# A change to a kernel

A Trainium2 kernel in raw Bass. Each change is traced through the code before it is run; then its result is given, and at the end why.

## The inputs

From the reference program:

~~~python
D_MODEL = 1024
BATCH = 1
SEQ = 512
DEPTH = 2
HEAD_DIM = 64
ROPE_THETA = 10000.0
NORM_EPS = 1e-6
BLOCK = 128
A_HEADS = 6
IDX_HEADS = 8
IDX_DIM = 64
TOPK_MAX = 256
B_GROUPS = ((128, 1), (512, 4), (2048, 16))
B_HEADS_PER_GROUP = 4
B_HEADS = B_HEADS_PER_GROUP * len(B_GROUPS)
C_HEADS = 8
C_KV_HEADS = 2
C_WINDOW = 128
N_BRANCHES = 3
D_FF = 4 * D_MODEL
IN_WIDTHS = (A_HEADS * HEAD_DIM, HEAD_DIM, HEAD_DIM,
             IDX_HEADS * IDX_DIM, IDX_DIM, IDX_HEADS,
             B_HEADS * HEAD_DIM, B_HEADS * HEAD_DIM, B_HEADS * HEAD_DIM,
             C_HEADS * HEAD_DIM, C_KV_HEADS * HEAD_DIM, C_KV_HEADS * HEAD_DIM,
             N_BRANCHES * D_MODEL)
IN_WIDTH = sum(IN_WIDTHS)
SB_HEADS = 4
MLA_HEADS = 4
RWKV_HEADS = 8
SB_WIDTH = SB_HEADS * HEAD_DIM
MLA_WIDTH = MLA_HEADS * HEAD_DIM
RWKV_WIDTH = RWKV_HEADS * HEAD_DIM
MIX_WIDTH = SB_WIDTH + MLA_WIDTH + RWKV_WIDTH
MLA_Q_LORA = 192
MLA_KV_LORA = 128
MLA_NOPE_DIM = 64
MLA_ROPE_DIM = 32
def setup_inputs(seed=0):
    out = dict(first_inputs(seed))
    for name, value in second_inputs(seed + 1).items():
        if name != "x":
            out[name + "_2"] = value
    return out
def setup_inputs(seed=0):
    import zlib
    import numpy as np
    out = dict(_drawn_inputs(seed))
    spreads = {}
    factors = {'idx_k_norm': 3.262,
     'sinks': 8.0,
     'mla_q_norm_2': 8.0,
     'mla_kv_norm_2': 8.0,
     'rwkv_w2_2': 3.809,
     'rwkv_a0_2': 6.695,
     'rwkv_gn_g_2': 8.0,
     'rwkv_gn_b_2': 8.0,
     'ffn_conv_b_2': 8.0}
    for name, (base, spread) in spreads.items():
        noise = np.random.default_rng([zlib.crc32(name.encode()), seed]).standard_normal(out[name].shape)
        drawn = base * np.exp(spread * noise) if base else spread * noise
        out[name] = __import__('jax').numpy.asarray(drawn.astype(out[name].dtype))
    for name, factor in factors.items():
        out[name] = (out[name] * factor).astype(out[name].dtype)
    return out
~~~

## The kernel

This version passes the check below. Parts that the changes do not touch are left out, as marked.

~~~python
from contextlib import ExitStack
import numpy as np
import concourse.bass as bass
from concourse import mybir
F32 = mybir.dt.float32
F32R = mybir.dt.float32r
I32 = mybir.dt.int32
ALU = mybir.AluOpType
ACT = mybir.ActivationFunctionType
AX_X = mybir.AxisListType.X
P = 128
L = 512
D = 1024
DC = D // P
TB = L // P
DEPTH = 2
HD = 64
# ... lines 18 to 24 left out
T_IK, T_AQ, T_AK, T_IQ, T_BQ, T_BK, T_CQ, T_CK = 0, 1, 4, 5, 9, 15, 21, 25
N_QK = 27
# ... lines 27 to 34 left out
S1_V = N_PROJ1
# ... lines 36 to 40 left out
P1_ATTN, P1_MLP, P1_IK, P1_SINK, P1_FINAL, P1_NSINK = 0, 8, 16, 17, 25, 40
# ... lines 42 to 45 left out
SB_HEADS, MLA_HEADS = 4, 4
Q_LORA, NOPE, RD = 192, 64, 32
QW = NOPE + RD
PAIRS, CH = 4, 64
# ... lines 50 to 70 left out
    def up(self, instruction, by=1):
        instruction.then_inc(self.sem, by)
        self.n += by
        return self.sem, self.base + self.n
class Banks:
    def __init__(self, start=0, count=8):
        self.fills, self.at, self.next, self.count = [start] * 8, {}, 0, count
    def plan(self, name):
        b = self.next
        self.next = (b + 1) % self.count
        self.fills[b] += 1
        self.at[name] = (b, self.fills[b], 0)
    def plan_body(self, names, times):
        at = []
        before = list(self.fills)
# ... lines 86 to 94 left out
def build(nc, d, debug=False, stop=None):
    ctx = ExitStack()
    with ctx:
# ... lines 98 to 110 left out
        prm = place("prm", 8896, 200)
        small = place("small", 9096, 64)
        ctx.enter_context(nc.sbuf_tensor("fence", [P, ROOM], F32))
        ps = ctx.enter_context(nc.psum_tensor("ps", [P, 8, L], F32))
        SHARED = ("rope_arg", "rope_sin", "squared", "root", "normed", "o_kept", "h_ready", "mixed", "w_hi", "w_lo",
                  "sq_used", "u_hi", "u_lo", "m_hi", "ahead", "ln_out", "spread", "turned", "part_hi", "part_lo", "next_hi",
                  "next_lo", "kept_prm", "u_lo_dve")
# ... lines 118 to 124 stand in the diff
        for turn, names in enumerate((SHARED + EVEN, SHARED + ODD)):
            sems = []
            own = [sem(f"{n}_{turn}") for n in ("act_own", "dve_own", "loaded")]
            sets.append((sems, [sem(f"bank{b}_full_{turn}") for b in range(8)], [sem(f"bank{b}_read_{turn}") for b in range(8)],
                         [sem(f"raw{i}_landed_{turn}") for i in range(4)], {n: sem(f"{n}_{turn}") for n in names}, *own))
        stored = sem("stored")
        sems, full, read, landed, S, act_own, dve_own, loaded = sets[0]
        def close_block():
            nonlocal sems, full, read, landed, S, act_own, dve_own, loaded
            nums = [x.num for x in sems]
            assert sorted(nums) == list(range(min(nums), max(nums) + 1))
            sems, full, read, landed, S, act_own, dve_own, loaded = sets[1 if sems is sets[0][0] else 0]
# ... lines 137 to 139 left out
        blk = cst[:, C1_BLK:C1_BLK + P]
        causal = cst[:, C1_CAUSAL:C1_CAUSAL + P]
        u_hi, u_lo = place("u_hi", 9160, DC, L, dt=F32R), place("u_lo", 13256, DC, L, dt=F32R)
        qk = place("qk", 34488, N_QK, L)
        av, bv = place("av", 48312, TB, HD), place("bv", 48568, TB, 12 * HD)
        cv, iw = place("cv", 51640, TB, 2 * HD), place("iw", 52152, TB, IDX_HEADS)
        cos, sin = place("cos", 52184, L)[:, :], place("sin", 52696, L)[:, :]
        four = place("four", 17352, 4, L)
        swp, ikn, iksq = four[:, 0:2, :], four[:, 2, :], four[:, 3, :]
        rstd = place("rstd", 19400, L)[:, :]
# ... lines 150 to 154 left out
        def weight_room(tag, at, raws, width=2048, split_at=None):
# ... lines 156 to 163 left out
        def fetch_ahead(sy, raw, w, k, width):
            for j in range(2):
                sy.dma_start(raw[:, j, 0:width], w[bass.ds(layer, 1), k + j, :, 0:width].rearrange("a p c -> p (a c)"))\
                  .then_inc(S["ahead"], 16)
            sy.wait_ge(S["ahead"], 32)
# ... lines 169 to 172 left out
        def come_ahead(sy):
            for j in range(2):
                sy.sem_inc(landed[j], 16)
        def bank_to_fill(pe, jobs, name, it=None):
            b, n, per = jobs.at[name]
            if per:
                pe.wait_ge(read[b], it * per + (n - 1))
            elif n > 1:
                pe.wait_ge(read[b], n - 1)
            return b
        def bank_filled(eng, jobs, name, it=None):
# ... lines 184 to 186 left out
        def read_of(jobs, name, it=None):
# ... lines 188 to 220 left out
        def token_inverse(dve, jobs, name, own, roots=1, eps=1e-6):
            b = bank_filled(dve, jobs, name)
            nc.vector.tensor_scalar(token_cols, ps[:, b, 0:2 * TB:2], 1.0 / D, eps, ALU.mult, ALU.add).then_inc(read[b], 1)
            dve.wait_ge(S["root"], roots)
            dve.wait_ge(*own.up(nc.vector.reciprocal(token_cols, token_cols)))
            nc.vector.tensor_copy(flat[:, :, :], token_cols.unsqueeze(2).to_broadcast([P, TB, P])).then_inc(S["spread"], 1)
# ... lines 227 to 241 left out
        def split_normed(act):
            for c in range(DC):
                act.wait_ge(S["normed"], c + 1)
                nc.scalar.activation(u_hi[:, c, :], normed[:, c, :], ACT.Copy).then_inc(S["u_hi"], 1)
        def low_part(eng, ops, c, done):
            eng.wait_ge(S["u_hi"], c + 1)
            ops.tensor_tensor(u_lo[:, c, :], normed[:, c, :], u_hi[:, c, :].bitcast(F32), ALU.subtract).then_inc(done, 1)
        def wait_low(pe, c):
            pe.wait_ge(S["u_lo_dve" if c % 2 else "u_lo"], c // 2 + 1)
        def norm_root(act, jobs, name, r):
            act.wait_ge(*read_of(jobs, name))
            nc.scalar.activation(r, r, ACT.Sqrt).then_inc(S["root"], 1)
# ... lines 254 to 258 left out
        def norm_apply(dve, gain, r, x, dst=None, lo=False):
            for c in range(DC):
                if c >= 4 and dst is None:
                    dve.wait_ge(S["u_lo"], c - 3)
# ... lines 263 to 269 left out
        def split_u_hi(act, x):
            for c in range(DC):
                act.wait_ge(S["normed"], c + 1)
                nc.scalar.activation(u_hi[:, c, :], x[:, c % 4, :], ACT.Copy).then_inc(S["u_hi"], 1)
        def lo_chunk(eng, x, c):
            eng.wait_ge(S["u_hi"], c + 1)
            eng.tensor_tensor(u_lo[:, c, :], x[:, c % 4, :], u_hi[:, c, :].bitcast(F32), ALU.subtract).then_inc(S["u_lo"], 1)
# ... lines 277 to 287 left out
        def product3(out, w_hi, w_lo, x_hi, x_lo, start, stop):
            nc.tensor.matmul(out, w_hi, x_hi, start=start, stop=False)
            nc.tensor.matmul(out, w_hi, x_lo, start=False, stop=False)
            return nc.tensor.matmul(out, w_lo, x_hi, start=False, stop=stop)
        def arriving(pe, tiles):
            for c in range(DC):
                pe.wait_ge(S["u_hi"], c + 1)
                for out, w_hi, w_lo in tiles:
                    nc.tensor.matmul(out, w_hi[:, c, :], u_hi[:, c, :], start=(c == 0), stop=False)
                    nc.tensor.matmul(out, w_lo[:, c, :], u_hi[:, c, :], start=False, stop=False)
                wait_low(pe, c)
                ms = [nc.tensor.matmul(out, w_hi[:, c, :], u_lo[:, c, :], start=False, stop=(c == DC - 1)) for out, w_hi, w_lo in tiles]
            return ms
        def dense_tile(pe, jobs, name, W, k, half, first_wait=None, it=None, x=None, first=0):
            b = bank_to_fill(pe, jobs, name, it)
            x_hi, x_lo = (u_hi, u_lo) if x is None else x
            w_hi, w_lo = (w[:, k % 2, 0:2048].rearrange("p (k c) -> p k c", c=256)[:, :, half * P:(half + 1) * P]
                          for w in W[1:])
            for c in range(DC):
                if first_wait is not None:
                    pe.wait_ge(first_wait, c + 1 + first)
# ... lines 309 to 327 stand in the diff
            nc.vector.tensor_tensor(WA_lo[:, i, :], WA_raw[:, i, :], WA_hi[:, i, :].bitcast(F32), ALU.subtract)\
              .then_inc(S["next_lo"], 1)
        SLABS2 = (10, 2, 3, 6, 7, 4, 5, 8, 9, 0, 1)
        WP_raw, WP_lo = place("raw_p", 17352, 3, 2048), place("w_lo_p", 17352, 3, 2048, dt=F32R)
        WP_hi = place("w_hi_p", 23496, 2, 2048, dt=F32R)
        SWAP_TO, SWAP_AT = 256 - RD, P + 64
        NORM_GAIN, NORM_SHIFT = 48, 56
        def fetch_next2(sy, layer, room):
            sy.wait_ge(S["kept_prm"], 1)
            sy.dma_start(prm[:, 0:N_P2], d["prm2"][layer:layer + 1].rearrange("a p c -> p (a c)")).then_inc(S["ahead"], 16)
            sy.wait_ge(*room)
            for i in range(AHEAD):
                to = WP_raw[:, i, :].rearrange("p (k c) -> p k c", c=256)
                cols = lambda k, at, n: (d["w2"][layer:layer + 1, k, :, 0:2048]
                                         .rearrange("a p (k c) -> p (a k) c", c=256)[:, :, at:at + n])
                if SLABS2[i] == T2_CQ // 2:
                    sy.dma_start(to[:, :, 0:SWAP_TO], cols(T2_CQ // 2, 0, SWAP_TO)).then_inc(S["ahead"], 16)
                    sy.dma_start(to[:, :, SWAP_TO:256], cols(T2_KRS // 2, SWAP_AT, RD)).then_inc(S["ahead"], 16)
                else:
                    sy.dma_start(to, cols(SLABS2[i], 0, 256)).then_inc(S["ahead"], 16)
        def next_hi2(act, i):
            act.wait_ge(S["ahead"], 16 * (AHEAD + 2))
# ... lines 350 to 356 left out
        jobs = Banks()
        jobs.plan("sum")
        with nc.Block() as block:
            @block.sync
            def _(sy):
                sy.dma_start(swp[:, 0, :].bitcast(I32), d["pos"]).then_inc(landed[0], 16)
                sy.dma_start(cst[:, 0:C1_ID], d["cst1"][:, 0:C1_ID]).then_inc(landed[0], 16)
                for c in range(DC):
                    sy.dma_start(h[:, c, :], d["x"][c]).then_inc(loaded, 16)
                sy.dma_start(cst[:, C1_ID:C1_CAUSAL], d["cst1"][:, C1_ID:C1_CAUSAL]).then_inc(landed[1], 16)
                fetch_next(sy, 0)
                sy.dma_start(cst[:, C1_CAUSAL:N_C1], d["cst1"][:, C1_CAUSAL:N_C1]).then_inc(landed[2], 16)
                sy.wait_ge(landed[2], 16)
            @block.tensor
            def _(pe, jobs=jobs):
                b = bank_to_fill(pe, jobs, "sum")
                pe.wait_ge(landed[1], 16)
# ... lines 374 to 379 left out
            def _(dve, jobs=jobs):
                own = Signal(dve_own)
                dve.wait_ge(landed[0], 32)
# ... lines 383 to 390 left out
                for dst, quarter in ((sin, 0.0), (cos, 0.25)):
# ... lines 392 to 401 left out
                    t = own.up(nc.vector.scalar_tensor_tensor(dst, iksq, -c3, dst, ALU.mult, ALU.add))
# ... lines 403 to 407 left out
                for i in range(AHEAD):
                    next_lo(dve, i)
                token_inverse(dve, jobs, "sum", own)
# ... lines 411 to 413 left out
            def _(act, jobs=jobs):
# ... lines 415 to 419 left out
                for c in range(DC):
                    nc.scalar.activation(squares8[:, c, :], h[:, c, :], ACT.Square).then_inc(S["squared"], 1)
                wave(1, cos)
                for i in range(AHEAD):
                    next_hi(act, i)
                token_root(act, jobs, "sum")
# ... lines 426 to 454 stand in the diff
                    pe.wait_ge(S["w_lo"], i - AHEAD + 1)
                elif i >= FULL_LO:
# ... lines 457 to 464 stand in the diff
            def split_a_lo(eng, i, done):
                eng.wait_ge(S["w_hi"], i + 1)
                eng.tensor_tensor(WA_lo[:, i % 4, :], WA_raw[:, i % 4, :], WA_hi[:, i % 3, :].bitcast(F32), ALU.subtract)\
                   .then_inc(done, 1)
            with nc.Block() as block:
                @block.sync
                def _(sy, jobs=jobs):
                    come_ahead(sy)
                    for i, k in list(enumerate(SLABS))[AHEAD:]:
# ... lines 474 to 480 stand in the diff
                        bs = [bank_to_fill(pe, jobs, ("t", t)) for t in ts]
                        tiles = [(ps[:, b, :], *(w.rearrange("p (k c) -> p k c", c=256)[:, :, t % 2 * P:(t % 2 + 1) * P]
                                                 for w in (WA_hi[:, i % 3, :], WA_lo[:, i % 4, :]))) for b, t in zip(bs, ts)]
                        if ts[0] == 0:
                            ms = arriving(pe, tiles)
                        else:
                            out, w_hi, w_lo = tiles[0]
                            ms = [product3(out, w_hi[:, c, :], w_lo[:, c, :], u_hi[:, c, :], u_lo[:, c, :], c == 0, c == DC - 1)
                                  for c in range(DC)][-1:]
# ... lines 490 to 504 stand in the diff
                        for e in range(2):
                            bank = bank_to_fill(pe, jobs, ("index", b, 2 * hp + e))
                            r = slice(HD * e, HD * e + HD)
# ... lines 508 to 530 stand in the diff
                    split_normed(act)
                    for i in range(AHEAD, FULL_LO):
                        split_a_hi(act, jobs, i)
                    def swap(i, src):
                        if i >= 2:
                            act.wait_ge(S["roped"], i - 1)
                        for q in range(4):
                            o = q ^ 1
                            nc.scalar.activation(halves[32 * q:32 * q + 32, i % 2, :], src[32 * o:32 * o + 32, :],
                                                 ACT.Copy).then_inc(S["swapped"], 1)
                    def index(b, hp):
                        for e in range(2):
                            bank = bank_filled(act, jobs, ("index", b, 2 * hp + e))
                            i = IDX_HEADS * (b - 1) + 2 * hp + e
                            if i >= 2:
                                act.wait_ge(S["iscored"], i - 1)
                            nc.scalar.activation(rel[:, e, 0:(b + 1) * P], ps[:, bank, 0:(b + 1) * P], ACT.Relu,
                                                 scale=HD ** -0.5).then_inc(read[bank], 1)
# ... lines 549 to 554 stand in the diff
                                    nc.scalar.activation(bv[:, tb, 256:768], ps[:, b, :], ACT.Copy).then_inc(read[b], 1)
                                else:
                                    at = 256
                                    nc.scalar.activation(bv[:, tb, 0:256], ps[:, b, 0:256], ACT.Copy)
                                    nc.scalar.activation(av[:, tb, :], ps[:, b, at:at + HD], ACT.Copy)
# ... lines 560 to 571 stand in the diff
                                    nc.scalar.activation(iksq, ikn, ACT.Square).then_inc(S["ik_squared"], 1)
# ... lines 573 to 581 stand in the diff
                                if n - 1 in INDEX_AT:
                                    index(*INDEX[INDEX_AT.index(n - 1)])
                            split_a_hi(act, jobs, i + 3)
                @block.gpsimd
                def _(pool):
                    for c in range(0, DC, 2):
                        low_part(pool, nc.gpsimd, c, S["u_lo"])
                    for i in range(FULL_LO, len(SLABS)):
                        split_a_lo(nc.gpsimd, i, S["slab_lo"])
                @block.vector
                def _(dve, jobs=jobs):
                    own = Signal(dve_own)
                    apply_and_low(dve, P1_ATTN)
                    for i in range(AHEAD, FULL_LO):
                        split_a_lo(nc.vector, i, S["w_lo"])
                    b = bank_filled(dve, jobs, ("t", 0))
                    nc.vector.tensor_copy(ikn, ps[:, b, :]).then_inc(read[b], 1)
                    def rope(i, t, src, done):
                        dve.wait_ge(S["swapped"], 4 * (i + 1))
# ... lines 601 to 608 stand in the diff
                    def index(b, hp):
                        w = (b + 1) * P
                        for e in range(2):
                            hd = 2 * hp + e
                            i = IDX_HEADS * (b - 1) + hd
                            dve.wait_ge(*read_of(jobs, ("index", b, hd)))
                            if i == 0:
                                for tb in range(TB):
                                    dve.wait_ge(*read_of(jobs, ("v", 0, tb)))
                            if hd == 0:
                                nc.vector.tensor_scalar(score[:, b - 1, 0:w], rel[:, e, 0:w], iw[:, b, hd:hd + 1], None,
                                                        ALU.mult).then_inc(S["iscored"], 1)
                            else:
                                dve.wait_ge(S["iscored"], i)
                                nc.vector.scalar_tensor_tensor(score[:, b - 1, 0:w], rel[:, e, 0:w], iw[:, b, hd:hd + 1],
                                                               score[:, b - 1, 0:w], ALU.mult, ALU.add).then_inc(S["iscored"], 1)
                        if hp == IDX_HEADS // 2 - 1:
                            dve.wait_ge(S["iscored"], IDX_HEADS * b)
                            dve.wait_ge(*own.up(nc.vector.tensor_tensor(score[:, b - 1, b * P:w], score[:, b - 1, b * P:w],
                                                                        causal, ALU.add)))
                    def topk():
                        for b in range(1, TB):
                            row = score[:, b - 1, 0:(b + 1) * P]
                            for _ in range(TOPK // 8):
                                yield b
                                dve.wait_ge(*own.up(nc.vector.max(out=small[:, 32:40], in_=row)))
                                dve.wait_ge(*own.up(nc.vector.match_replace(out=row, in_to_replace=small[:, 32:40],
                                                                            in_values=row, imm_value=TAKEN)))
                            dve.wait_ge(*own.up(nc.vector.tensor_scalar(row, row, TAKEN / 2, NEG, ALU.is_gt, ALU.mult)))
                    picks = topk()
                    row = next(picks)
                    rope_bank(0, 1)
                    b = bank_filled(dve, jobs, "ik_sum")
# ... lines 642 to 648 stand in the diff
                    rope(1, T_IK, ikn, (dve_own, 1, own.n))
                    for n, t in enumerate(TILES):
                        if n < 2:
                            continue
                        rope_bank(n, t)
                        if n - 1 in INDEX_AT:
                            index(*INDEX[INDEX_AT.index(n - 1)])
                        for _ in range(2 + n % 2):
                            if row is not None and n - 1 >= INDEX_AT[row * IDX_HEADS // 2 - 1]:
                                row = next(picks, None)
                    while row is not None:
                        row = next(picks, None)
            close_block()
            b_units = [("B", j, r) for r in range(TB) for j in range(B_GROUP_HEADS // 2)]
            c_units = [("C", j, b) for b in range(TB) for j in range(C_HEADS // 2)]
            a_units = [("A", j, b) for b in range(TB) for j in range(A_HEADS // 2)]
# ... lines 665 to 704 left out
            with nc.Block() as block:
# ... lines 706 to 713 left out
                def _(pe, jobs=jobs):
                    def logits(k):
                        br, j, b = units[k]
                        w = unit_width(units[k])
                        for part in range(2 if br == "B" else 1):
                            for e in range(2):
                                bank = bank_to_fill(pe, jobs, ("logits", k, part, e))
                                r = half(e)
                                if br == "A":
                                    nc.tensor.matmul(ps[:, bank, 0:w], qk[r, T_AQ + j, b * P:(b + 1) * P],
                                                     qk[r, T_AK, 0:w], start=True, stop=True).then_inc(full[bank], 1)
# ... lines 725 to 731 left out
                                else:
                                    for g in (1, 2):
                                        rows = slice(b, L, TB)
# ... lines 735 to 738 left out
                    def turn(k):
                        x, w = exps(k)
                        n = w // P
                        for part, cs in enumerate(turned(k)):
                            if k in BY_DVE:
                                pe.wait_ge(S["scaled_dve"], 2 * BY_DVE.index(k) + 1 + cs[-1] // n)
# ... lines 745 to 755 left out
                    def values(k):
                        br, j, b = units[k]
                        n = unit_width(units[k]) // P
                        for part in range(len(turned(k))):
                            pe.wait_ge(*read_of(jobs, ("pt", k, part)))
                        bank = bank_to_fill(pe, jobs, ("o", k))
                        for c in range(n):
                            for e in range(2):
                                hd = 2 * j + e
                                if br == "A":
                                    v = av[:, c, :]
                                elif br == "C":
                                    v = cv[:, b + 1 - n + c, hd // 4 * HD:(hd // 4 + 1) * HD]
                                elif c < 4:
                                    v = bv[:, c, hd * HD:(hd + 1) * HD]
                                else:
                                    v = bv[:, b, (4 * (c - 3) + hd) * HD:(4 * (c - 3) + hd + 1) * HD]
                                m = nc.tensor.matmul(ps[half(e), bank, 0:P], v, pt[:, k % 2, (e * n + c) * P:(e * n + c + 1) * P],
                                                     start=(c == 0), stop=(c == n - 1), skip_group_check=True)
                        m.then_inc(full[bank], 1)
# ... lines 776 to 792 left out
                def _(act, jobs=jobs):
                    for s0, s1, s2, s3, s4 in steps():
# ... lines 795 to 808 left out
                        if s2 == len(units) - 4:
                            act.wait_ge(S["ahead"], 32)
# ... lines 811 to 830 left out
                def _(dve, jobs=jobs):
                    own = Signal(dve_own)
                    dve.wait_ge(*own.up(nc.vector.tensor_scalar(prm[:, P1_NSINK:P1_NSINK + C_HEADS],
                                                                prm[:, P1_SINK:P1_SINK + C_HEADS], -1.0, None, ALU.mult)))
                    for s0, s1, s2, s3, s4 in steps():
                        if s0 is not None:
# ... lines 837 to 863 left out
                            elif br == "C":
                                sink = slice(2 * j, 2 * j + 2)
                                dve.wait_ge(*own.up(nc.vector.tensor_tensor(mn, part0, prm[:, P1_NSINK:P1_NSINK + C_HEADS][:, sink],
# ... lines 867 to 900 left out
            m_hi, m_lo = place("m_hi", 26568, DC, L, dt=F32R), place("m_lo", 30664, DC, L, dt=F32R)
# ... lines 902 to 912 left out
            with nc.Block() as block:
                @block.sync
                def _(sy, jobs=jobs):
                    def fetch(k, j):
                        sy.dma_start(WC[0][:, j, :], d["w1"][bass.ds(layer, 1), bass.ds(k, 1)].rearrange("a b p c -> p (a b c)"))\
                          .then_inc(landed[j], 16)
# ... lines 919 to 960 left out
                def _(act, jobs=jobs):
                    act.wait_ge(landed[0], 16)
                    nc.scalar.activation(WC[1][:, 0, FIRST:SLOT], WC[0][:, 0, FIRST:SLOT], ACT.Copy).then_inc(S["w_hi"], 1)
                    act.wait_ge(landed[1], 16)
                    split_w_hi(act, WC, 1, 2, SLOT)
                    with act.Fori(0, DC // 2) as it:
                        for q in range(2):
                            act.wait_ge(S["gated"], it * 2 + (q + 1))
                            for j in range(3):
                                b = bank_filled(act, jobs, ("gate", q, j), it)
                                nc.scalar.activation(gate[:, j, :], ps[:, b, :], ACT.Sigmoid).then_inc(read[b], 1)
                                if j == 1:
                                    act.wait_ge(landed[0], it * 32 + 16 * (q + 2))
                                    split_w_hi(act, WC, 0, None, SLOT)
                            act.wait_ge(S["gated"], it * 2 + (q + 2))
                            nc.scalar.activation(m_hi[:, bass.ds(it * 2 + q, 1), :].rearrange("p a c -> p (a c)"), gtmp[:, 0, :],
                                                 ACT.Copy).then_inc(S["m_hi"], 1)
                            act.wait_ge(landed[1], it * 32 + 16 * (q + 2))
# ... lines 979 to 986 left out
                    for k in range(2, N_WO):
                        act.wait_ge(landed[k % 2], 16 * ((N_MERGE + k) // 2 + 1))
# ... lines 989 to 993 left out
                    act.wait_ge(S["ahead"], 16 * AHEAD)
# ... lines 995 to 1002 left out
                def _(dve, jobs=jobs):
                    dve.sem_inc(S["gated"], 1)
                    dve.sem_inc(S["m_lo"], 1)
# ... lines 1006 to 1009 left out
                    with dve.Fori(0, DC // 2) as it:
                        for q in range(2):
                            for j in range(3):
# ... lines 1013 to 1017 left out
                                if j == 0:
                                    dve.wait_ge(S["m_lo"], it * 2 + (q + 1))
# ... lines 1020 to 1025 left out
                            nc.vector.tensor_tensor(gtmp[:, 0, :], gtmp[:, 0, :], gtmp[:, 2, :], ALU.add).then_inc(S["gated"], 1)
# ... lines 1027 to 1029 left out
                            nc.vector.tensor_tensor(m_lo[:, t, :].rearrange("p a c -> p (a c)"), gtmp[:, 0, :],
                                                    m_hi[:, t, :].rearrange("p a c -> p (a c)").bitcast(F32), ALU.subtract)\
                              .then_inc(S["m_lo"], 1)
# ... lines 1033 to 1053 left out
            def row(t):
# ... lines 1055 to 1060 left out
            with nc.Block() as block:
                @block.sync
                def _(sy, jobs=jobs):
                    def fetch(k, j):
                        sy.dma_start(WF[0][:, j, :], d["w1"][bass.ds(layer, 1), bass.ds(k, 1), :, 0:2048]
                                     .rearrange("a b p c -> p (a b c)")).then_inc(landed[j], 16)
# ... lines 1067 to 1078 left out
                    else:
                        for c in (slice(0, C1_ID), slice(C2_CAUSAL, C2_SIN)):
                            sy.dma_start(cst[:, c], d["cst2"][:, c]).then_inc(loaded, 16)
                        for to, frm in ((slice(0, 96), slice(0, 96)), (slice(96, P), slice(64, 96))):
                            sy.dma_start(cst[to, C2_SIN:N_C2], d["cst2"][frm, C2_SIN:N_C2]).then_inc(loaded, 16)
# ... lines 1084 to 1096 left out
                            dense_tile(pe, jobs, ("up", t), WF, t // 2, t % 2, it=hf)
# ... lines 1098 to 1144 left out
                def _(act, jobs=jobs):
                    act.sem_inc(S["w_hi"], AHEAD)
                    for hf in range(2):
                        def split(k):
                            if AHEAD * (hf == 0) <= k < NS:
                                act.wait_ge(landed[k % 2], hf * (8 * NS) + 16 * (k // 2 + 1))
# ... lines 1151 to 1156 left out
                        for t in range(HF):
# ... lines 1158 to 1161 left out
                            nc.scalar.activation(hid_hi[:, row(t), :], hid[:, t % 2, :], ACT.Copy).then_inc(S["m_hi"], 1)
# ... lines 1163 to 1174 left out
                def _(pool):
                    pool.sem_inc(S["w_lo"], AHEAD)
# ... lines 1177 to 1183 left out
                    if layer == DEPTH - 1:
# ... lines 1185 to 1190 left out
                        nc.gpsimd.tensor_copy(i4[HD:P, :, 0, :], i4[HD:P, :, 1, :]).then_inc(S["k_ready"], 1)
# ... lines 1192 to 1243 left out
        before = place("before", 15304, PAIRS, L)[:, :, :]
# ... lines 1245 to 1252 left out
        def shifted_low(eng, ops, c, done):
            eng.wait_ge(S["ln_out"], c + 1)
            ops.tensor_tensor(u_lo[:, c, :], h[:, c, :], u_hi[:, c, :].bitcast(F32), ALU.subtract).then_inc(done, 1)
        for layer in range(DEPTH):
            SLABS = SLABS2
            TILES = [2 * k + half for k in SLABS for half in range(2) if 2 * k + half != T2_KRS]
            AT = {t: n for n, t in enumerate(TILES)}
            HALF = SLABS.index(T2_KRS // 2)
            of_slab = lambda i: [n for n, t in enumerate(TILES) if t // 2 == SLABS[i]]
# ... lines 1262 to 1281 left out
            def slab_ready(pe, i):
                if i == HALF + 1:
                    pe.wait_ge(S["slab_lo_dve"], 1)
                elif i >= AHEAD:
                    pe.wait_ge(S["slab_lo"], i - 1 - (i > HALF + 1))
            with nc.Block() as block:
                @block.sync
                def _(sy, jobs=jobs):
                    come_ahead(sy)
                    for i, k in list(enumerate((*SLABS, S2_V)))[AHEAD:]:
# ... lines 1292 to 1294 left out
                        sy.dma_start(WP_raw[:, i % 3, :],
                                     d["w2"][bass.ds(layer, 1), k, :, 0:2048].rearrange("a p c -> p (a c)"))\
                          .then_inc(landed[i % 3], 16)
# ... lines 1298 to 1300 left out
                        if i == 3:
                            sy.dma_start(mla_w[:, :], d["w2"][bass.ds(layer, 1), S2_MLA, :, 0:2048].rearrange("a p c -> p (a c)"))\
                              .then_inc(landed[3], 16)
                    sy.wait_ge(landed[3], 16)
                @block.tensor
                def _(pe, jobs=jobs):
                    for n, t in enumerate(TILES):
# ... lines 1308 to 1322 left out
                        if n == SUM_AT[0]:
                            b = bank_to_fill(pe, jobs, "cq_sum")
                            pe.wait_ge(S["mla_squared"], 2)
# ... lines 1326 to 1328 left out
                        if n == SUM_AT[1]:
                            b = bank_to_fill(pe, jobs, "ckv_sum")
                            pe.wait_ge(S["mla_squared"], 3)
# ... lines 1332 to 1342 left out
                        if n in KK_AT:
# ... lines 1344 to 1346 left out
                            nc.tensor.matmul(ps[:, b, :], blk, alpha[:, p, :], start=True, stop=True).then_inc(full[b], 1)
# ... lines 1348 to 1350 left out
                    for tb in range(TB):
                        b = bank_to_fill(pe, jobs, ("v", tb))
                        for c in range(DC):
                            tok = slice(tb * P, (tb + 1) * P)
# ... lines 1355 to 1366 left out
                    act.sem_inc(S["w_hi"], AHEAD)
# ... lines 1368 to 1846 left out
            def chain_pe(pe, jobs, c, what):
# ... lines 1848 to 1864 left out
                tok = slice(c * CH, (c + 1) * CH)
# ... lines 1866 to 1878 left out
            def front_pe(pe, jobs, g, what):
# ... lines 1880 to 1882 left out
                for j in range(2 * PAIRS):
                    c, p = 2 * g + j // PAIRS, j % PAIRS
                    tok = slice(c * CH, (c + 1) * CH)
# ... lines 1886 to 2346 left out
                            dense_tile(pe, jobs, ("up", j), W2, j, 1, it=it)
# ... lines 2348 to 2351 left out
                        dense_tile(pe, jobs, ("up", f"t{j}"), W2, j, 1)
# ... lines 2353 to 2585 left out
def _first_weights(w_in, w_a, w_b, w_c, w_o, w_up, w_down):
    o = W_OFF
    r = lambda name, n, at=0: list(range(o[name] + at, o[name] + at + n))
    qk = (r("ik", 64) * 2 + r("aq", 384) + r("ak", 64) * 2 + r("iq", 512) + r("bq", 768) + r("bk", 768) + r("cq", 512)
# ... lines 2590 to 2627 left out
def _second_weights(w_in, w_uq, w_ukv, w2, a2, g2, w_o, w_up, w_down):
# ... lines 2629 to 2637 left out
    swapped = [QW * hd + c for hd in range(MLA_HEADS) for c in r(0, NOPE) + r(NOPE + RD // 2, RD // 2) + r(NOPE, RD // 2)]
# ... lines 2639 to 2674 left out
def layout(x):
# ... lines 2676 to 2683 left out
    prm = np.zeros((DEPTH, P, N_P1), np.float32)
    for l in range(DEPTH):
        prm[l, :, P1_ATTN:P1_ATTN + 8] = _columns(f("attn_norm")[l])
        prm[l, :, P1_MLP:P1_MLP + 8] = _columns(f("mlp_norm")[l])
        prm[l, :, P1_IK] = np.tile(f("idx_k_norm")[l], 2)
# ... lines 2689 to 2695 left out
    prm = np.zeros((DEPTH, P, N_P2), np.float32)
    for l in range(DEPTH):
        for n, at in (("rwkv_mu", P2_MU), ("rwkv_w0", P2_W0), ("rwkv_a0", P2_A0), ("rwkv_k_k", P2_KK), ("rwkv_k_a", P2_KA),
                      ("rwkv_r_k", P2_RK), ("rwkv_gn_g", P2_GNG), ("rwkv_gn_b", P2_GNB), ("mla_kv_norm", P2_KVN),
                      ("ln1_g", P2_LN1G), ("ln1_b", P2_LN1B), ("ln2_g", P2_LN2G), ("ln2_b", P2_LN2B),
                      ("ffn_conv_w", P2_CW), ("ffn_conv_b", P2_CB)):
# ... lines 2702 to 2720 left out
~~~

## The check

Each version is built for the chip and then run in the instruction-level simulator with its race detector on. The run must end, and the outputs must be finite and agree with the reference within bounds. A version can fail by a data race, a semaphore race, a deadlock, NaN or inf, wrong values, a read of memory that it has not written, or a refusal by the build. The simulator fills memory that was never written with NaN and refuses most reads of bytes that still belong to an earlier tile.

## Change 1, to the kernel above

~~~diff
--- before.py
+++ after.py
@@ -118,7 +118,7 @@
         EVEN = ("row_min", "exped", "den_ready", "scaled", "scaled_dve", "first_hi", "hidden_kept", "slab_used", "relu_kept", "hid_sq", "q_kept",
                 "q_ready", "k_ready", "sb_exp", "sb_abs", "sb_soft", "sb_masked", "sb_arg", "sb_weight", "centered",
                 "shifted", "gelu", "added", "w_sum", "w_mean")
-        ODD = ("swapped", "roped", "ik_squared", "ik_normed", "iscored", "gated", "m_lo", "prm_ready", "mla_squared",
+        ODD = ("v_half", "swapped", "roped", "ik_squared", "ik_normed", "iscored", "gated", "m_lo", "prm_ready", "mla_squared",
                "lora_in", "kk_sq", "kk_root", "sq_plus", "nd_ready", "scaled_in", "state_ready", "lora_landed", "slab_lo", "slab_lo_dve",
                "kept_exp", "factored", "biased", "weighed")
         sets = []
@@ -309,19 +309,37 @@
                 m = product3(ps[:, b, :], w_hi[:, c, :], w_lo[:, c, :], x_hi[:, c, :], x_lo[:, c, :],
                              c == 0, c == DC - 1)
             m.then_inc(full[b], 1)
-        SLABS = (0, S1_V, S1_V + 3, 2, 3, 4, 13, 1, 5, 6, 7, 8, 9, 10, 11, 12, S1_V + 1, S1_V + 2)
+        SLABS = (0, S1_V, S1_V + 3, 2, 3, 4, 12, 1, 5, 6, 7, 8, 9, 10, 11, S1_V + 1, S1_V + 2)
+        SHARED_TILE = {T_IK: T_AK, T_CK: T_CK + 1}
+        V_WIDTH = (2 * 256 - 56, 2 * 256)
         WA_raw, WA_lo = place("raw_a", 19912, 4, 2048), place("w_lo_a", 19912, 4, 2048, dt=F32R)
         WA_hi = place("w_hi_a", 28104, 3, 2048, dt=F32R)
         AHEAD = 2
         squares8 = place("squares8", 13256, DC, L)
-        def w1_slab(layer, k):
-            return d["w1"][layer:layer + 1, k].rearrange("a p c -> p (a c)")
+        def w1_pieces(layer, i):
+            k = SLABS[i]
+            to = WA_raw[:, i % 4, :].rearrange("p (k c) -> p k c", c=256)
+            of = lambda k: d["w1"][layer:layer + 1, k, :, 0:2048].rearrange("a p (k c) -> p (a k) c", c=256)
+            if k >= S1_V:
+                first = i if i % 2 else i - 1
+                to = WA_raw[:, i % 4, :].rearrange("p (k c) -> p k c", c=512)
+                rows = slice((i - first) * DC // 2, (i - first + 1) * DC // 2)
+                return [(to[:, :, 256 * e:256 * (e + 1)], of(SLABS[first + e])[:, rows, :]) for e in range(2)]
+            shared = [(t, o) for t, o in SHARED_TILE.items() if t // 2 == k]
+            if not shared:
+                return [(to, of(k))]
+            t, o = shared[0]
+            a, b = t % 2 * P + HD, o % 2 * P
+            at = [(slice(0, a), k, slice(0, a)), (slice(a, a + HD), o // 2, slice(b, b + HD)), (slice(a + HD, 256), k, slice(a + HD, 256))]
+            return [(to[:, :, x], of(j)[:, :, y]) for x, j, y in at if x.start < x.stop]
+        AHEAD_DMAS = 1 + sum(len(w1_pieces(0, i)) for i in range(AHEAD))
         def fetch_next(sy, layer):
             sy.dma_start(prm[:, 0:N_P1], d["prm1"][layer:layer + 1].rearrange("a p c -> p (a c)")).then_inc(S["ahead"], 16)
             for i in range(AHEAD):
-                sy.dma_start(WA_raw[:, i, :], w1_slab(layer, SLABS[i])[:, 0:2048]).then_inc(S["ahead"], 16)
+                for to, of in w1_pieces(layer, i):
+                    sy.dma_start(to, of).then_inc(S["ahead"], 16)
         def next_hi(act, i):
-            act.wait_ge(S["ahead"], 16 * (AHEAD + 1))
+            act.wait_ge(S["ahead"], 16 * AHEAD_DMAS)
             nc.scalar.activation(WA_hi[:, i, :], WA_raw[:, i, :], ACT.Copy).then_inc(S["next_hi"], 1)
         def next_lo(dve, i):
             dve.wait_ge(S["next_hi"], i + 1)
@@ -426,29 +444,31 @@
         close_block()
         for layer in range(DEPTH):
             VPAIR = [i for i, k in enumerate(SLABS) if k >= S1_V][0::2]
-            TILES = [t for k in SLABS if k < S1_V for t in (2 * k, 2 * k + 1) if t < N_QK]
+            of_slab = lambda k: [t for t in (2 * k, 2 * k + 1) if k < S1_V and t < N_QK and t not in SHARED_TILE.values()]
+            TILES = [t for k in SLABS for t in of_slab(k)]
             INDEX = [(b, hp) for b in range(1, TB) for hp in range(IDX_HEADS // 2)]
-            INDEX_AT = [5 + i for i in range(len(INDEX))]
+            INDEX_AT = [4 + i for i in range(len(INDEX))]
             FULL_LO = 3
             def last_of(i):
                 k = SLABS[i]
-                return ("t", min(2 * k + 1, N_QK - 1)) if k < S1_V else ("v", int(i > VPAIR[0] + 1), TB - 1)
+                return ("t", of_slab(k)[-1]) if k < S1_V else ("v", int(i > VPAIR[0] + 1), TB - 1)
+            def landings(i):
+                return 16 * sum(1 if j < AHEAD else len(w1_pieces(0, j)) for j in range(i % 4, i + 1, 4))
             jobs = Banks(count=6)
             halves = ps[:, 6:8, :]
             for i, k in enumerate(SLABS):
                 if i in VPAIR:
                     for tb in range(TB):
                         jobs.plan(("v", VPAIR.index(i), tb))
-                for t in (2 * k, 2 * k + 1):
-                    if k < S1_V and t < N_QK:
-                        jobs.plan(("t", t))
-                        if t == 1:
-                            jobs.plan("ik_sum")
-                        n = TILES.index(t)
-                        if n in INDEX_AT:
-                            b, hp = INDEX[INDEX_AT.index(n)]
-                            for e in range(2):
-                                jobs.plan(("index", b, 2 * hp + e))
+                    if i == VPAIR[0]:
+                        jobs.plan("ik_sum")
+                for t in of_slab(k):
+                    jobs.plan(("t", t))
+                    n = TILES.index(t)
+                    if n in INDEX_AT:
+                        b, hp = INDEX[INDEX_AT.index(n)]
+                        for e in range(2):
+                            jobs.plan(("index", b, 2 * hp + e))
             rel = four[:, 2:4, :]
             def slab_ready(pe, i):
                 if AHEAD <= i < FULL_LO:
@@ -457,8 +477,10 @@
                     pe.wait_ge(S["slab_lo"], i - FULL_LO + 1)
             def split_a_hi(act, jobs, i):
                 if i < len(SLABS):
-                    act.wait_ge(landed[i % 4], 16 * (i // 4 + 1))
-                    if i >= 3:
+                    act.wait_ge(landed[i % 4], landings(i))
+                    if i - 3 == VPAIR[0]:
+                        act.wait_ge(S["v_half"], 1)
+                    elif i >= 3:
                         b, n, _ = jobs.at[last_of(i - 3)]
                         act.wait_ge(full[b], n)
                     nc.scalar.activation(WA_hi[:, i % 3, :], WA_raw[:, i % 4, :], ACT.Copy).then_inc(S["w_hi"], 1)
@@ -474,7 +496,8 @@
                         if i >= 4:
                             b, n, _ = jobs.at[last_of(i - 4)]
                             sy.wait_ge(full[b], n)
-                        sy.dma_start(WA_raw[:, i % 4, :], w1_slab(layer, k)[:, 0:2048]).then_inc(landed[i % 4], 16)
+                        for to, of in w1_pieces(layer, i):
+                            sy.dma_start(to, of).then_inc(landed[i % 4], 16)
                 @block.tensor
                 def _(pe, jobs=jobs):
                     def tile(i, *ts):
@@ -490,15 +513,25 @@
                         for b, m in zip(bs, ms):
                             m.then_inc(full[b], 1)
                     def values(i, s):
-                        w_hi, w_lo = (w.rearrange("p s (k c) -> p k s c", c=256)
-                                      for w in (WA_hi[:, i % 3:i % 3 + 2, :], WA_lo[:, i % 4:i % 4 + 2, :]))
-                        for tb in range(TB):
-                            b = bank_to_fill(pe, jobs, ("v", s, tb))
-                            tok = slice(tb, L, TB) if s == 1 else slice(tb * P, (tb + 1) * P)
-                            out = ps[:, b, :].rearrange("p (s c) -> p s c", c=256)
-                            for c in range(DC):
-                                m = product3(out, u_hi[:, c, tok], u_lo[:, c, tok], w_hi[:, c], w_lo[:, c], c == 0, c == DC - 1)
-                            m.then_inc(full[b], 1)
+                        for kh in range(2):
+                            slab_ready(pe, i + kh)
+                            w_hi, w_lo = (w.rearrange("p (k c) -> p k c", c=512)[:, :, 0:V_WIDTH[s]]
+                                          for w in (WA_hi[:, (i + kh) % 3, :], WA_lo[:, (i + kh) % 4, :]))
+                            for tb in range(TB):
+                                b = bank_to_fill(pe, jobs, ("v", s, tb)) if kh == 0 else jobs.at["v", s, tb][0]
+                                tok = slice(tb, L, TB) if s == 1 else slice(tb * P, (tb + 1) * P)
+                                for k in range(DC // 2):
+                                    c = kh * DC // 2 + k
+                                    m = product3(ps[:, b, 0:V_WIDTH[s]], u_hi[:, c, tok], u_lo[:, c, tok], w_hi[:, k, :], w_lo[:, k, :],
+                                                 c == 0, c == DC - 1)
+                                if kh == 1:
+                                    m.then_inc(full[b], 1)
+                                elif (s, tb) == (0, TB - 1):
+                                    m.then_inc(S["v_half"], 1)
+                                if (s, kh, tb) == (0, 0, 0):
+                                    b = bank_to_fill(pe, jobs, "ik_sum")
+                                    pe.wait_ge(S["ik_squared"], 1)
+                                    nc.tensor.matmul(ps[:, b, :], blk, iksq, start=True, stop=True).then_inc(full[b], 1)
                     def index(b, hp):
                         if b == 1:
                             pe.wait_ge(S["roped"], 1 + TILES.index(T_IQ + hp))
@@ -508,23 +541,18 @@
                             nc.tensor.matmul(ps[:, bank, 0:(b + 1) * P], qk[r, T_IQ + hp, b * P:(b + 1) * P],
                                              qk[r, T_IK, 0:(b + 1) * P], start=True, stop=True).then_inc(full[bank], 1)
                     for i, k in enumerate(SLABS):
-                        slab_ready(pe, i)
                         if i in VPAIR:
-                            slab_ready(pe, i + 1)
                             values(i, VPAIR.index(i))
-                        for t in (2 * k, 2 * k + 1):
-                            if k < S1_V and t < N_QK:
-                                if t == 0:
-                                    tile(i, 0, 1)
-                                elif t > 1:
-                                    tile(i, t)
-                                if t == 1:
-                                    b = bank_to_fill(pe, jobs, "ik_sum")
-                                    pe.wait_ge(S["ik_squared"], 1)
-                                    nc.tensor.matmul(ps[:, b, :], blk, iksq, start=True, stop=True).then_inc(full[b], 1)
-                                n = TILES.index(t)
-                                if n in INDEX_AT:
-                                    index(*INDEX[INDEX_AT.index(n)])
+                        elif k < S1_V:
+                            slab_ready(pe, i)
+                        for t in of_slab(k):
+                            if t == 0:
+                                tile(i, 0, 1)
+                            elif t > 1:
+                                tile(i, t)
+                            n = TILES.index(t)
+                            if n in INDEX_AT:
+                                index(*INDEX[INDEX_AT.index(n)])
                 @block.scalar
                 def _(act, jobs=jobs):
                     act.sem_inc(S["w_hi"], AHEAD)
@@ -549,6 +577,11 @@
                     for i, k in enumerate(SLABS):
                         if i in VPAIR:
                             s = VPAIR.index(i)
+                            if s == 0:
+                                norm_root(act, jobs, "ik_sum", rstd)
+                                act.wait_ge(S["ik_normed"], 1)
+                                swap(1, ikn)
+                            split_a_hi(act, jobs, i + 3)
                             for tb in range(TB):
                                 b = bank_filled(act, jobs, ("v", s, tb))
                                 if s == 1:
@@ -560,12 +593,9 @@
                                     nc.scalar.activation(cv[:, tb, :], ps[:, b, at + HD:at + 3 * HD], ACT.Copy)
                                     nc.scalar.activation(iw[:, tb, :], ps[:, b, at + 3 * HD:at + 3 * HD + IDX_HEADS], ACT.Copy,
                                                          scale=IDX_HEADS ** -0.5).then_inc(read[b], 1)
-                            split_a_hi(act, jobs, i + 3)
                             split_a_hi(act, jobs, i + 4)
                         elif i - 1 not in VPAIR:
-                            for t in (2 * k, 2 * k + 1):
-                                if t >= N_QK:
-                                    continue
+                            for t in of_slab(k):
                                 n = TILES.index(t)
                                 if n == 0:
                                     act.wait_ge(*read_of(jobs, ("t", 0)))
@@ -573,9 +603,6 @@
                                 elif n == 1:
                                     b = bank_filled(act, jobs, ("t", 1))
                                     swap(0, ps[:, b, :])
-                                    norm_root(act, jobs, "ik_sum", rstd)
-                                    act.wait_ge(S["ik_normed"], 1)
-                                    swap(1, ikn)
                                 else:
                                     b = bank_filled(act, jobs, ("t", t))
                                     swap(n, ps[:, b, :])
@@ -601,8 +628,16 @@
                         nc.vector.tensor_tensor(qk[:, t, :], src, cos, ALU.mult).then_inc(*done[:2])
                         dve.wait_ge(*own.up(nc.vector.tensor_tensor(halves[:, i % 2, :], halves[:, i % 2, :], sin, ALU.mult)))
                         dve.wait_ge(done[0], done[2])
-                        nc.vector.tensor_tensor(qk[:, t, :], qk[:, t, :], halves[:, i % 2, :], ALU.add)\
-                          .then_inc(S["roped"], 1)
+                        if t in SHARED_TILE:
+                            lower, upper = slice(0, HD), slice(HD, P)
+                            for to, row, frm in ((SHARED_TILE[t], upper, upper), (SHARED_TILE[t], lower, upper), (t, upper, lower)):
+                                dve.wait_ge(*own.up(nc.vector.tensor_tensor(qk[row, to, :], qk[frm, t, :], halves[frm, i % 2, :],
+                                                                            ALU.add)))
+                            nc.vector.tensor_tensor(qk[lower, t, :], qk[lower, t, :], halves[lower, i % 2, :], ALU.add)\
+                              .then_inc(S["roped"], 1)
+                        else:
+                            nc.vector.tensor_tensor(qk[:, t, :], qk[:, t, :], halves[:, i % 2, :], ALU.add)\
+                              .then_inc(S["roped"], 1)
                     def rope_bank(i, t):
                         b = bank_filled(dve, jobs, ("t", t))
                         rope(i, t, ps[:, b, :], (read[b], 1, jobs.at["t", t][1]))
@@ -642,7 +677,7 @@
                     nc.vector.tensor_scalar(rstd, ps[:, b, :], 1.0 / HD, 1e-6, ALU.mult, ALU.add).then_inc(read[b], 1)
                     dve.wait_ge(S["root"], 1)
                     dve.wait_ge(*own.up(nc.vector.reciprocal(rstd, rstd)))
-                    nc.vector.scalar_tensor_tensor(ikn, ikn, prm[:, P1_IK:P1_IK + 1], rstd, ALU.mult, ALU.mult)\
+                    nc.vector.scalar_tensor_tensor(ikn[0:HD], ikn[0:HD], prm[0:HD, P1_IK:P1_IK + 1], rstd[0:HD], ALU.mult, ALU.mult)\
                       .then_inc(S["ik_normed"], 1)
                     dve.wait_ge(S["ik_normed"], 1)
                     own.n += 1
~~~

### Trace

1. Hunks in order.
- Semaphores: "v_half" joins ODD.
- Weights: SLABS drops slab 13 and moves 12 to position 6. SHARED_TILE, V_WIDTH and w1_pieces are new; fetch_next issues several DMAs per slab on S["ahead"], and next_hi waits for AHEAD_DMAS.
- Plan: tiles 4 and 26 leave TILES, INDEX_AT starts at 4, landings(i) is new, and "ik_sum" is planned after the first four v jobs.
- split_a_hi: new landed counts, and v_half for i = 4.
- Sync: one DMA per piece.
- PE: values runs in two K halves with ik_sum inside; slab_ready moves.
- ACT: ik root and swap(1) move to i = 1; split_a_hi(i+3) precedes evacuation.
- DVE: rope writes shared tiles by 64-partition halves; ik normalisation covers partitions 0-63.

2. Semaphore total. Each set has 24 shared + 8 + 8 + 4 + 3 = 47. EVEN has 25 and ODD now 24. With "stored" this gives 2*47 + 49 + 1 = 144. The first block uses set 0, and close_block moves to ODD, which holds v_half, for this block.

3. Do the pieces cover each slab?
- i=0, k=0: t=0, o=4, a=64, b=0. Columns 0:64 come from slab 0, 64:128 from slab 2 columns 0:64 (ak), 128:256 from slab 0. Three DMAs.
- i=6, k=12: t=25, o=26, a=192. Columns 0:192 come from slab 12, 192:256 from slab 13 columns 0:64; the empty third is filtered out. Two DMAs.
- i=1 and 2: first=1, rows 0:4 and 4:8, each with two 256-column halves from S1_V and S1_V+3. i=15 and 16: first=15, likewise.
Each side is [128,4,256] for V, and every 2048-word slot is filled. AHEAD_DMAS = 1+3+2 = 6, the exact number fetch_next issues.

4. Can a landed wait pass early? landings(2)=32 (two DMAs); landings(4)=16*(1+1)=32, where slab 0 counts once through come_ahead; landings(6)=16*(2+2)=64; landings(15)=16*(1+1+1+2)=80; landings(16)=16*(1+1+1+1+2)=96. A DMA for i is issued only after `sy.wait_ge(full[b], n)` of last_of(i-4), which follows use of the slot's split data. So later increments cannot fill an earlier count, and each wait takes the complete sum the DMA page asks for.

5. Bank plan against PE order. t0 has bank 0 and t1 bank 1; v00..v03 take 2,3,4,5; ik_sum takes bank 0, fill 2; t5 takes bank 1, fill 2. PE runs v00 for k=0..3, then ik_sum, which waits read[0]>=1 from `tensor_copy(ikn, ...)` and ik_squared from ACT n=0. Then it runs v01..v03, and in kh=1 all four for k=4..7. Per-bank order agrees.
Four groups stay open, each in its own bank. The PSUM page's danger is a second start in the same bank and quadrant; ik_sum starts in bank 0, so no bits of 2-5 are cleared. start is c==0 and stop is c==7, with full incremented only at kh=1.

6. Width: s=0 uses 456 columns. ACT reads to at+3*HD+IDX_HEADS = 256+192+8 = 456, exactly the end. s=1 writes and reads 512. No unwritten PSUM column is read, and each output fits one 2 KiB bank.

7. Is slab 1's hi overwritten too soon? split_a_hi(4) writes slot 1 after v_half, attached to the last kh=0 matmul at tb=3. Matmuls complete in order, so every slab 1 product is finished; kh=1 reads hi slot 2 and lo slot 2. Slab 1's lo was made in the preceding work. split_a_hi(5) writes slot 2 after full of ("v",0,3). Pool's lo for slab 4 writes slot 0, whose DMA waited for t1. For s=1 the slots are hi 0 and 1, lo 3 and 0, each taken by its own modulo index.

8. Deadlock around i=1. ACT: ik square, swap(0), split 3 (needs t1 full), norm_root (needs DVE's read of ik_sum), ik_normed, swap(1), split 4, evacuations, split 5. DVE: lo 2, ikn copy, rope 0 after swapped 4, ik_sum, root, reciprocal, ik_normed, rope 1 after swapped 8. PE needs ik_squared for ik_sum, and w_lo>=1 for kh=1, whose source is split 2, issued before the ACT loop. V banks are fresh. No cycle appears.
At the end, split 15 comes at i=12 and split 16 at i=13, both before the ACT waits for v1; slab_ready(16) asks slab_lo>=14, the last Pool increment. Splits 17 to 19 are guarded by `i < len(SLABS)`.

9. Index schedule. TILES begins 0,1,5,6,7,8,9,24,25,2,3 and has 25 entries. After n=4,5,6,7 PE asks roped>=3,4,5,6 for tiles 5,6,7,8, all ropes of earlier filled tiles. ACT and DVE perform index at n-1, up to n=16, inside 24. topk row 1 begins at n-1>=7, after the DVE's index(1,3) call; row 3 uses INDEX_AT[11]=15. All readers follow the planned bank order.

10. Shared rope, t=0. The full multiply is awaited through done. Then qk[64:128,4] and qk[0:64,4] are written from upper inputs, then qk[64:128,0] from lower inputs, then the lower half in place. Upper is read twice before it is overwritten, and each step is waited through own.up. The final roped increment therefore covers all writes before PE reads T_IK or ACT reuses halves. Tile 25 fills 26 the same way.
`row` is local to rope, so picks are unaffected. Each add has one SBUF input and one PSUM input, both starting at partition 0 or both at 64. The output starts at 0 or 64. The swap code already moves partition groups; the Trainium skill does not state a rule against a shifted DVE output.

11. Upper ikn now holds raw ak. Could the normalisation damage it? The multiply is limited to [0:HD], so ak only passes through rope. The square sum over blk stays right for the lower half if blk is block-diagonal by 64, as the former duplicate with 1.0/HD implies. ACT swaps upper ikn after having waited for the copy through read_of t0, and DVE rope follows swapped>=8. rel overwrites ikn and iksq only after swap(5) has waited roped>=4 and norm_root waited for ik_sum's read.

12. Left out: the body of the second-layer fetch_next site and the ck part of the weight layout. Printed next_hi uses the new count, and the waits of 32 and 16*AHEAD accompany fetch_ahead or differently sized fetches. The printed T_CK..26 span fits one duplicated head per tile.

13. Weighing: nothing printed fails. The riskiest access is the early overwrite of hi slot 1 by slab 4, closed by `act.wait_ge(S["v_half"], 1)`; next is the in-place redistribution, closed by its own.up waits. The remaining doubt lies in unseen counts on "ahead" and the ck layout. The forecast is a pass.

Verdict before the run: it passes the check (chance of passing: 85 in 100).

### Result

The version passed the check. It also gave the right result on a Trainium2 chip.

## Why change 1 passed

A near version failed with a data race:

~~~text
RaceCondition: Single-core race (core 0)
WRITE(qk_55) without proper synchronization with prior op READ(qk_55) which is DVE instruction #48, but this WRITE is only synchronized with DVE instructions through #46.
Prior Instruction I-1583 : DVE TensorTensor out=[dt.float32@qk_55_set+2048:[[13824, 64], [1, 512]]] in=[dt.float32@qk_55_set+884736:[[13824, 64], [1, 512]], dt.float32@ps_set+265728:[[4096, 64], [1, 512]]] op=AluOpType.add 
Current Instruction I-1584 : DVE TensorTensor out=[dt.float32@qk_55_set+884736:[[13824, 64], [1, 512]]] in=[dt.float32@qk_55_set:[[13824, 64], [1, 512]], dt.float32@ps_set+3584:[[4096, 64], [1, 512]]] op=AluOpType.add 
~~~

From that version to this one:

~~~diff
--- before.py
+++ after.py
@@ -632,5 +632,6 @@
                             lower, upper = slice(0, HD), slice(HD, P)
                             for to, row, frm in ((SHARED_TILE[t], upper, upper), (SHARED_TILE[t], lower, upper), (t, upper, lower)):
-                                nc.vector.tensor_tensor(qk[row, to, :], qk[frm, t, :], halves[frm, i % 2, :], ALU.add)
+                                dve.wait_ge(*own.up(nc.vector.tensor_tensor(qk[row, to, :], qk[frm, t, :], halves[frm, i % 2, :],
+                                                                            ALU.add)))
                             nc.vector.tensor_tensor(qk[lower, t, :], qk[lower, t, :], halves[lower, i % 2, :], ALU.add)\
                               .then_inc(S["roped"], 1)
~~~

The easiest place to break is the shared branch of `rope`. Tile 0's upper 64 partitions hold ak products. They feed two adds, into `qk[upper, 4]` and `qk[lower, 4]`, and the third add then overwrites them with ik data taken from the lower half. The line that keeps this right is `dve.wait_ge(*own.up(nc.vector.tensor_tensor(qk[row, to, :], ...)))`: each add completes before the next is issued.

The near version lacked only that wait, and its message names the pair. I-1583 reads `qk_55_set+884736`, which is 64 × 13824, partition 64 of tile 0. Its output is at +2048 = 4 × 512, tile 4. I-1584 writes +884736. The PSUM input at +265728 is 64 × 4096 + 7 × 512, the upper half of bank 7, which is `halves[:, 1, :]` for i = 1. So the second and third adds collide as write after read, with DVE waited only through #46 while the read is #48.

The deciding rule comes from the message: program order on DVE does not count as synchronisation for this pair. The Vector page says the DRAIN does not make a same-engine read after write safe; it measures no write after read. The near version on a chip: not run. The passing version gave the right result there.

The trace in hindsight. The forecast was right. Step 10 decided it: it lists the two upper reads before the overwrite and closes them with the `own.up` waits, exactly the lines the near version lacks. Recounted and matching: 144 semaphores, `AHEAD_DMAS` 6, landed counts 32, 32, 64, 80 and 96, 25 tiles, 17 slabs, 14 Pool increments, 456 columns. Step 11 rested on an assumed form of `blk`, and step 12 guessed at unseen waits on "ahead" and at the ck layout. The pass settles that those did no damage in the check. The chip's right result settles the shifted-partition DVE outputs of step 10 for this kernel.

To carry over. When one full-width DVE write is split into several partial ones that rearrange a tile in place, list which later piece overwrites what an earlier piece still reads, and look for a completion wait between each such pair.
